# A change to a kernel

A Trainium2 kernel in Tile. Each change is traced through the code before it is run; then its result is given, and at the end why.

## The inputs

From the reference program:

~~~python
D_MODEL = 1024
BATCH = 1
SEQ = 1024
DEPTH = 1
CTX_LEN = 256
GRID_W = 64
RET_HEADS = 4
RET_DK = 128
RET_DV = 128
RET_QK = RET_HEADS * RET_DK
RET_V = RET_HEADS * RET_DV
DIFF_HEADS = 4
DIFF_HD = 64
DIFF_DV = 2 * DIFF_HD
DIFF_QK = DIFF_HEADS * 2 * DIFF_HD
DIFF_V = DIFF_HEADS * DIFF_DV
MIX_WIDTH = RET_V + DIFF_V
IN_COLS = 2 * RET_QK + 2 * RET_V + 2 * DIFF_QK + DIFF_V
D_FF = 2816
CONV_WIDTH = 3
CHUNK = 128
Q_BLOCK = 128
ROPE_BASE = 10000.0
EPS = 1e-6
GN_EPS = 1e-5
N_MOD = 6
kernel_name = "hybrid_retention_diffattn_dit_layer"
_drawn_inputs = setup_inputs
def setup_inputs(seed: int = 0) -> dict:
    key = jax.random.key(seed)
    ks = jax.random.split(key, 20)
    f32 = jnp.float32
    D = D_MODEL
    a = 5.0 + jnp.arange(RET_HEADS, dtype=f32)
    base_logit = jnp.log(2.0 ** a - 1.0)
    return {
        "x": jax.random.normal(ks[0], (BATCH, SEQ, D), f32),
        "c": jax.random.normal(ks[1], (BATCH, D), f32),
        "ctx": jax.random.normal(ks[2], (BATCH, CTX_LEN, D), f32),
        "c_ctx": jax.random.normal(ks[3], (D,), f32),
        "w_mod": jax.random.normal(ks[4], (DEPTH, D, N_MOD * D), f32) * (0.5 * D ** -0.5),
        "b_mod": jax.random.normal(ks[5], (DEPTH, N_MOD * D), f32) * 0.02,
        "norm1_g": 1.0 + 0.02 * jax.random.normal(ks[6], (DEPTH, D), f32),
        "w_in": jax.random.normal(ks[7], (DEPTH, D, IN_COLS), f32) * D ** -0.5,
        "ret_decay_logit": base_logit[None, None, :] + 0.1 * jax.random.normal(ks[8], (DEPTH, 2, RET_HEADS), f32),
        "ret_gn_g": 1.0 + 0.02 * jax.random.normal(ks[9], (DEPTH, 2, RET_V), f32),
        "diff_lambda": 0.1 * jax.random.normal(ks[10], (DEPTH, 4, DIFF_HD), f32),
        "diff_subln_g": 1.0 + 0.02 * jax.random.normal(ks[11], (DEPTH, DIFF_V), f32),
        "w_out": jax.random.normal(ks[12], (DEPTH, MIX_WIDTH, D), f32) * MIX_WIDTH ** -0.5,
        "norm2_g": 1.0 + 0.02 * jax.random.normal(ks[13], (DEPTH, D), f32),
        "w_up": jax.random.normal(ks[14], (DEPTH, D, 2 * D_FF), f32) * D ** -0.5,
        "conv_w": jax.random.normal(ks[15], (DEPTH, CONV_WIDTH, 2 * D_FF), f32) * CONV_WIDTH ** -0.5,
        "conv_b": 0.02 * jax.random.normal(ks[16], (DEPTH, 2 * D_FF), f32),
        "w_down": jax.random.normal(ks[17], (DEPTH, D_FF, D), f32) * D_FF ** -0.5,
        "final_g": 1.0 + 0.02 * jax.random.normal(ks[18], (D,), f32),
    }
def setup_inputs(seed=0):
    import zlib
    import numpy as np
    out = dict(_drawn_inputs(seed))
    spreads = {}
    factors = {'norm1_g': 6.214,
     'ret_gn_g': 8.0,
     'diff_lambda': 5.072,
     'diff_subln_g': 8.0,
     'norm2_g': 8.0,
     'conv_b': 8.0,
     'final_g': 2.903}
    for name, (base, spread) in spreads.items():
        noise = np.random.default_rng([zlib.crc32(name.encode()), seed]).standard_normal(out[name].shape)
        drawn = base * np.exp(spread * noise) if base else spread * noise
        out[name] = __import__('jax').numpy.asarray(drawn.astype(out[name].dtype))
    for name, factor in factors.items():
        out[name] = (out[name] * factor).astype(out[name].dtype)
    return out
~~~

## The kernel

This version passes the check below. Parts that the changes do not touch are left out, as marked.

~~~python
import itertools
from contextlib import ExitStack, nullcontext
import concourse.bass as bass
import concourse.tile as tile
from concourse import mybir
from concourse._compat import with_exitstack
F32 = mybir.dt.float32
F32R = mybir.dt.float32r
BF16 = mybir.dt.bfloat16
AF = mybir.ActivationFunctionType
ALU = mybir.AluOpType
AX = mybir.AxisListType
PSUM = bass.MemoryType.PSUM
DRAM = bass.MemoryType.DRAM
P = 128
D = 1024
KD = D // P
# ... lines 18 to 53 left out
OPS = dict(S="scores", M="least", E="exp", R="ratio", C="combine", T="turn", K="turned", V="values", O="out", Q="square", f="rstd", n="norm", Y="final", h="high", l="low")
# ... lines 55 to 63 left out
    ctxt: bass.AP,
    cols: bass.AP,
    rows: bass.AP,
    consts: bass.AP,
    rope: bass.AP,
    w_mod: bass.AP,
    w_mod2: bass.AP,
    w_in: bass.AP,
    w_out: bass.AP,
    w_up: bass.AP,
    w_down: bass.AP,
    out: bass.AP,
):
    nc = tc.nc
    mm = nc.tensor.matmul
    kp = ctx.enter_context(tc.tile_pool(name="kp", bufs=1))
    edge = ctx.enter_context(tc.tile_pool(name="edge", bufs=1, side="right"))
    dr = ctx.enter_context(tc.tile_pool(name="dr", bufs=1, space=DRAM))
    cl = kp.tile([P, NCOLS], F32, name="cl")
    nc.sync.dma_start(out=cl, in_=cols)
    def pad(pool, n):
        nc.vector.memset(pool.tile([P, n // 4], F32, name="pad", bufs=1), 0.0)
    pad(kp, 96)
    pad(edge, 224)
    ident = kp.tile([P, P], F32, name="ident")
    nc.sync.dma_start(out=ident, in_=consts[:, K_ID : K_ID + P])
    mhalf = kp.tile([P, 32], F32, name="mhalf")
    nc.vector.memset(mhalf, -0.5)
    ones = kp.tile([P, P], F32, name="ones")
    nc.vector.memset(ones, 1.0)
    def rsqrt(out_ap, in_ap, mul, eps, n):
        nc.vector.tensor_scalar(out=out_ap, in0=in_ap, scalar1=mul, scalar2=eps, op0=ALU.mult, op1=ALU.add)
        nc.gpsimd.tensor_tensor(out=out_ap, in0=out_ap, in1=mhalf[:, :n], op=ALU.pow)
    def in_order(start):
        last = {}
        for ins in nc.cur_bb.bb.instructions[start:]:
            if ins.engine not in FORCE:
                continue
            if ins.engine in last:
                tc.add_manual_dep(ins, last[ins.engine].name, mybir.DependencyInfo(mybir.DependencyClass.NoSync, mybir.DependencyReason.DATA), reason="order")
            last[ins.engine] = ins
    def passes(ps, lt, rt, first, last, more=False):
        lh, ll = lt
        rh, rl = rt
        mm(ps, lh, rh, start=first, stop=False, skip_group_check=more)
        mm(ps, lh, rl, start=False, stop=False, skip_group_check=more)
        mm(ps, ll, rh, start=False, stop=last, skip_group_check=more)
    rqk_d = [dr.tile([P, 2, L], F32, name=f"rqk{h}") for h in range(H)]
    kvg_d = [dr.tile([P, H, 3, 2, P], F32, name=f"kvg{g}") for g in range(NKT // 2)]
    g1_d = dr.tile([P, D], F32, name="g1d")
    g2_d = dr.tile([P, D], F32, name="g2d")
    dq_d = [dr.tile([64, 2, 2, L], F32, name=f"dq{h}") for h in range(H)]
    dk_d = [dr.tile([64, 2, 2, LK], F32, name=f"dk{h}") for h in range(H)]
    dv_d = dr.tile([LK, 512], F32, name="dvd")
    x1_d = [dr.tile([P, D], F32, name=f"x1d{t}") for t in range(NT)]
    M = NF // 2
    a_d = [[dr.tile([P, 2, 512], F32, name=f"ad{i}_{m}") for m in range(M)] for i in range(3)]
    a_d.append([dr.tile([P, 2, 512], F32, name=f"ad3_{m}") for m in range((M + 1) // 2)])
    yr_d = [dr.tile([P, 2, H, 512], F32, name=f"yrd{i}") for i in range(2)]
    m2 = kp.tile([P, 2, KD], F32, name="m2")
    nlam = kp.tile([P, 1], F32, name="nlam")
    subg = kp.tile([P, H], F32, name="subg")
    aload = ctx.enter_context(ExitStack())
    with ExitStack() as p1:
        pctx = p1.enter_context(ExitStack())
        first = ExitStack()
        xr = first.enter_context(tc.tile_pool(name="xr", bufs=1, side="right"))
        hp = p1.enter_context(tc.tile_pool(name="hp", bufs=1))
        psx = p1.enter_context(ExitStack())
        pst = psx.enter_context(tc.tile_pool(name="pst1", bufs=3, space=PSUM, side="right"))
        psl = p1.enter_context(ExitStack())
        ps_a = psl.enter_context(tc.tile_pool(name="psa1", bufs=2, space=PSUM))
        psbS = psx.enter_context(ExitStack())
        ps_b = psbS.enter_context(tc.tile_pool(name="psb1", bufs=3, space=PSUM))
        banks = dict(mm=itertools.cycle([ps_b] * 3 + [ps_a] * 2))
        def mm_tile(name):
            return next(banks["mm"]).tile([P, 512], F32, name=name, tag="mm")
        def tr_tile(shape, name):
            return next(banks["tr"]).tile(shape, F32, name=name, tag="tr")
        ev = p1.enter_context(tc.tile_pool(name="ev", bufs=2))
# ... lines 144 to 149 stand in the diff
        csil = hp.tile([P, KD, 2], F32, name="csil")
        nc.scalar.activation(csil.rearrange("p k t -> p (k t)"), cl[:, COL_C : COL_C + 16], AF.Silu)
        def split_slice(src, pool):
            raw = wr.tile([P, 2, 512], F32, name="raw")
            nc.sync.dma_start(out=raw, in_=src)
            whi = pool.tile([P, 2, 512], F32R, name="whi")
            wlo = pool.tile([P, 2, 512], F32R, name="wlo")
            nc.scalar.copy(whi, raw)
            nc.vector.tensor_tensor(out=wlo, in0=raw, in1=r32(whi), op=ALU.subtract)
            return whi, wlo
        def stream_parts(b):
            sl = []
            def more():
                kk = len(sl)
                sl.append(split_slice(w_in[b][:, 2 * kk : 2 * kk + 2, :], m2p if (b, kk) in ((5, 1), (2, 3)) else wp))
            def get(k, c0, c1):
                return tuple(t[:, k % 2, c0:c1] for t in sl[k // 2])
            return get, more
        def stream_block(b):
            get, more = stream_parts(b)
            for _ in range(KD // 2):
                more()
            return get
        rp = p1.enter_context(tc.tile_pool(name="rp", bufs=1))
        late = p1.enter_context(ExitStack())
        wr = late.enter_context(tc.tile_pool(name="wr", bufs=2))
        def lat_lhs(t, k):
            return tuple(hT[a][t // 4][:, k, (t % 4) * P : (t % 4 + 1) * P] for a in range(2))
        def ctx_lhs(t, k):
            return tuple(cT[a][:, k, t * P : (t + 1) * P] for a in range(2))
        def load_rope(kind):
            rtab = [rp.tile([P, 2, 512], F32, name=f"rtab{i}") for i in range(2)]
            for i in range(2):
                nc.sync.dma_start(out=rtab[i], in_=rope[:, kind, :, i * 512 : (i + 1) * 512])
            return rtab
        def load_kv(h, g, nm, s0):
            kv = rt.tile([P, 2, 2, P], F32, name=nm, bufs=3 + (s0 == 0))
            nc.sync.dma_start(out=kv, in_=kvg_d[g][:, h, s0 : s0 + 2])
            return kv
        def kvg_row(s):
            return lambda c: kvg_d[c // 2][:, :, s, c % 2, :]
        def dv_row(c):
            return dv_d[c * P : (c + 1) * P, :].rearrange("p (h e) -> p h e", h=H)
        class Pair:
            def __init__(self, n):
                self.h, self.g = divmod(n, NT // 2)
                self.qk = rt.tile([P, 2, 2, P], F32, name="qk")
                nc.sync.dma_start(out=self.qk, in_=rqk_d[self.h][:, :, 2 * self.g * P : (2 * self.g + 2) * P].rearrange("p i (s l) -> p i s l", s=2))
            def score(self):
                kv = load_kv(self.h, self.g + 1, "kvo", 1)
                self.v, self.sg = kv[:, 0], kv[:, 1]
                over = [P, 2, 2, P]
                self.qq = rt.tile(over, F32, name="qq")
                nc.gpsimd.tensor_tensor(out=self.qq, in0=self.qk[:, 0].unsqueeze(2).to_broadcast(over), in1=qd[:, self.h].unsqueeze(1).to_broadcast(over), op=ALU.mult)
                pc = tr_tile([P, 2, P], "pc2")
                for s in range(2):
                    mm(pc[:, s, :], self.qk[:, 1, s, :], self.qk[:, 0, s, :], start=True, stop=True)
                self.sc = rt.tile(over, F32, name="sc")
                nc.vector.tensor_tensor(out=self.sc, in0=pc.unsqueeze(2).to_broadcast(over), in1=dec[:, self.h].unsqueeze(1).to_broadcast(over), op=ALU.mult)
            def output(self, s):
                if s == 0:
                    self.po = tr_tile([P, 2, 2, P], "po")
                for d in range(2):
                    mm(self.po[:, s, d, :], self.sc[:, s, d, :], self.v[:, s, :], start=True, stop=False)
                    mm(self.po[:, s, d, :], self.qq[:, s, d, :], states_at[self.h][d][:, 2 * self.g + s, :], start=False, stop=True)
            def squares(self):
                self.o = rt.tile([P, 2, 2, P], F32, name="o")
                nc.scalar.copy(self.o, self.po)
                jk = rt.tile([P, P], BF16, name="jk")
                self.ss = rt.tile([P, 4], F32, name="ss")
                for i in range(4):
                    nc.scalar.activation(jk, self.o[:, i // 2, i % 2, :], AF.Square, accum_out=self.ss[:, i : i + 1])
                nc.scalar.activation(self.ss, self.ss, AF.Identity, bias=geps)
                nc.gpsimd.tensor_tensor(out=self.ss, in0=self.ss, in1=mhalf[:, :4], op=ALU.pow)
            def gate(self):
                for i in range(4):
                    o = self.o[:, i // 2, i % 2, :]
                    nc.vector.scalar_tensor_tensor(out=o, in0=o, scalar=self.ss[:, i : i + 1], in1=gn[:, i % 2, self.h * P : (self.h + 1) * P], op0=ALU.mult, op1=ALU.mult)
                self.y = rt.tile([P, 2, P], F32, name="y")
                nc.gpsimd.tensor_tensor(out=self.y, in0=self.o[:, :, 0, :], in1=self.o[:, :, 1, :], op=ALU.add)
# ... lines 230 to 240 left out
        def states(heads):
# ... lines 242 to 250 left out
            def scaled_keys(i):
                h, d = seq[i][:2]
                ks = rt.tile([P, 2, P], F32, name="ks")
                nc.scalar.activation(ks, kvs[i][:, 0], AF.Copy, scale=kd[:, h, d : d + 1])
# ... lines 255 to 258 left out
            for i, (h, d, g, cs) in enumerate(seq):
# ... lines 260 to 267 left out
                for c in cs:
                    mm(pu[:, c, :], ks[:, c, :], kv[:, 1, c, :], start=True, stop=True)
# ... lines 270 to 321 left out
        def natural(wget, lhs, tiles, finish):
            for t in tiles:
                pt = mm_tile("pn")
                for k in range(KD):
                    passes(pt, lhs(t, k), wget(k, 0, 512), k == 0, k == KD - 1)
                    tick()
                finish(t, pt)
        def store_to(dst, func=AF.Copy, scale=1.0, c0=0, center=False):
            def fin(t, pt):
                st = ev.tile([P, 4, P], F32, name="st")
                nc.scalar.activation(st.rearrange("p h e -> p (h e)"), pt, func, scale=scale)
# ... lines 333 to 345 left out
        def rotated(pt, dst, rtab, blk, scale, col0, h, hf):
            xa = ev.tile([P, 512], F32, name="xa")
            xb = ev.tile([P, 512], F32, name="xb")
            for q in (0, 64):
                nc.scalar.activation(xb[q : q + 64, :], pt[64 - q : P - q, :], AF.Copy, scale=scale)
            cs, sn = rtab[hf][:, 0, :], rtab[hf][:, 1, :]
            nc.vector.scalar_tensor_tensor(out=xa, in0=pt, scalar=scale, in1=cs, op0=ALU.mult, op1=ALU.mult)
# ... lines 353 to 368 left out
        def transposed(wget, dst, rtab, blk, scale, col0, order, nat=False):
            todo = None
            for h, hf in order:
                pt = mm_tile("pl")
                for k in range(KD):
                    passes(pt, wget(k, h * P, (h + 1) * P), tuple(hT[a][hf][:, k, :] for a in range(2)), k == 0, k == KD - 1)
# ... lines 375 to 377 left out
                xa = rotated(pt, dst, rtab, blk, scale, col0, h, hf)
# ... lines 379 to 403 left out
        def turned_sums(i, acc):
            if i in (0, 3):
                dst = g1_d if i == 0 else g2_d
                for n in range(2):
                    pg = pst.tile([P, 512], F32, name="pg", tag="tr")
                    mm(pg, ones, acc[:, n * 512 : (n + 1) * 512], start=True, stop=True)
                    st = ev.tile([P, 512], F32, name="st")
                    nc.scalar.copy(st, pg)
                    nc.sync.dma_start(out=dst[:, n * 512 : (n + 1) * 512], in_=st)
            else:
                pg = pst.tile([P, KD, 2], F32, name="pg2", tag="tr")
                for d in range(KD):
                    mm(pg[:, d, :], acc[:, d * P : (d + 1) * P], ones[:, 0:2], start=True, stop=True)
                if i == 1:
                    nc.vector.tensor_copy(m2[:, 0, :], pg[:, :, 0])
                else:
                    nc.vector.tensor_scalar(out=m2[:, 1, :], in0=pg[:, :, 0], scalar1=1.0, scalar2=None, op0=ALU.add)
                    nc.vector.tensor_tensor(out=m2[:, 1, :], in0=m2[:, 1, :], in1=cl[:, COL_N2 : COL_N2 + KD], op=ALU.mult)
        by_head = [(h, hf) for h in range(H) for hf in range(2)]
        m2c = p1.enter_context(ExitStack())
        with ExitStack() as p0:
            xp = p0.enter_context(tc.tile_pool(name="xp", bufs=1))
            cz = xp.tile([P, KD, 32], F32, name="cz")
            nc.gpsimd.memset(cz, 0.0)
            nc.vector.tensor_copy(cz[:, :, 0:2], csil)
            fold = xp.tile([P, 2], F32, name="fold")
            nc.vector.tensor_tensor(out=fold, in0=ident[:, 0:2], in1=ident[:, 32:34], op=ALU.add)
            for g in (64, 96):
                nc.vector.tensor_tensor(out=fold, in0=fold, in1=ident[:, g : g + 2], op=ALU.add)
            bsc = xp.tile([P, KD], F32, name="bsc", bufs=7)
            nc.vector.tensor_scalar(out=bsc, in0=cl[:, COL_BMOD + 8 : COL_BMOD + 16], scalar1=1.0, scalar2=None, op0=ALU.add)
            def mod_load(d, q):
                wt = xp.tile([P, 4, 2 * P], F32, name="wt", bufs=5)
                nc.sync.dma_start(out=wt, in_=w_mod[d][:, 4 * q : 4 * q + 4, :])
                wts[d, q] = wt
            def mod_part(d, q):
                wt = wts.pop((d, q))
                for g in range(4):
                    mm(mods[32 * g : 32 * g + 32, d % 2], cz[:, 4 * q + g, :], wt[:, g, :], start=(q == 0), stop=(q == 1))
            def mod_row(d):
                rws[d] = xp.tile([P, 2 * P], F32, name="rw", bufs=2)
                nc.scalar.copy(rws[d], mods[:, d % 2])
            def mod_sums(d):
                rw = rws.pop(d)
                pm = pst.tile([P, 2, 2], F32, name="pm", tag="tr")
                for j in range(2):
                    mm(pm[:, j, :], rw[:, j * P : (j + 1) * P], fold, start=True, stop=True)
                nc.vector.tensor_scalar(out=mcol[:, d, 1, :], in0=pm[:, 1, :], scalar1=bsc[:, d : d + 1], scalar2=cl[:, COL_N1 + d : COL_N1 + d + 1], op0=ALU.add, op1=ALU.mult)
                nc.vector.tensor_scalar(out=mcol[:, d, 0, :], in0=pm[:, 0, :], scalar1=cl[:, COL_BMOD + d : COL_BMOD + d + 1], scalar2=None, op0=ALU.add)
            def square(xt, col):
                sq = xp.tile([P, D], BF16, name="sq", bufs=1)
                nc.scalar.activation(sq, xt, AF.Square, accum_out=sm[:, col : col + 1])
            def power(col):
                rsqrt(sm[:, col : col + 1], sm[:, col : col + 1], 1.0 / D, EPS, 1)
            def scale(xt, col, c0=0, c1=D):
                nc.vector.tensor_scalar(out=xt[:, c0:c1], in0=xt[:, c0:c1], scalar1=sm[:, col : col + 1], scalar2=None, op0=ALU.mult)
            def modulate(tiles, d, who, hi, lo):
                n = len(tiles) * P
                pt = pst.tile([P, 512], F32, name="pt", tag="tr")
                for i, t in enumerate(tiles):
                    nc.tensor.transpose(pt[:, i * P : (i + 1) * P], t[:, d * P : (d + 1) * P], ident)
                sh = mcol[:, d, 0, who : who + 1]
                a = mcol[:, d, 1, who : who + 1]
                nc.scalar.activation(hi, pt[:, :n], AF.Identity, scale=a, bias=sh)
                tmp = xp.tile([P, 512], F32, name="tmp", bufs=2)
                nc.vector.tensor_scalar(out=tmp[:, :n], in0=pt[:, :n], scalar1=a, scalar2=sh, op0=ALU.mult, op1=ALU.add)
                eng = nc.gpsimd if d % 2 else nc.vector
                eng.tensor_tensor(out=lo, in0=tmp[:, :n], in1=r32(hi), op=ALU.subtract)
            mods, wts, rws = mm_tile("pr").rearrange("p (a b) -> p a b", a=2), {}, {}
            part = [mm_tile("pn") for _ in range(4)]
            sl, raws, xc = [], [], []
            xs1 = [xp.tile([P, D], F32, name=f"xs1_{t}") for t in range(4)]
            def wget(k, c0, c1):
                return tuple(t[:, k % 2, c0:c1] for t in sl[k // 2])
            def w_load(kk, n=1):
                raws.append(wr.tile([P, 2, 512], F32, name="raw"))
                for i in range(0, 2, 2 // n):
                    nc.sync.dma_start(out=raws[-1][:, i : i + 2 // n], in_=w_in[6][:, 2 * kk + i : 2 * kk + i + 2 // n, :])
            def w_split(i0=0, i1=2):
                if i0 == 0:
                    sl.append(tuple(wp.tile([P, 2, 512], F32R, name=nm) for nm in ("whi", "wlo")))
                hi, lo = (t[:, i0:i1] for t in sl[-1])
                raw = raws[len(sl) - 1][:, i0:i1]
# ... lines 487 to 510 stand in the diff
            mod_load(2, 0)
            turn_over(4)
            mod_part(0, 0)
            turn_over(10)
            square(xs0[0], 2)
            square(xs0[1], 3)
            power(2)
            power(3)
            scale(xs0[0], 2)
            square(xs0[2], 4)
            mod_part(0, 1)
            mod_load(2, 1)
            w_load(1)
            turn_over(2)
            mod_row(0)
            power(4)
            scale(xs0[1], 3)
            square(xs0[3], 5)
            mod_sums(0)
            turn_over(4)
            scale(xs0[2], 4)
            power(5)
            w_split(0, 1)
            scale(xs0[3], 5, 0, 2 * P)
            latents(0, 0)
            mod_part(1, 0)
            mod_part(1, 1)
            mod_row(1)
            mod_load(3, 0)
            mod_load(3, 1)
            scale(xs0[3], 5, 2 * P, D)
            w_split(1, 2)
            for k in range(KD):
                part_products((0, 1), k)
                if k == 0:
                    mod_sums(1)
                    latents(0, 1)
                if k < 2:
# ... lines 549 to 557 stand in the diff
                if n < KD:
                    for q in range(2):
                        mod_load(n, q)
                if k in (0, 2):
                    w_load(2 + k // 2)
                part_products((2, 3), k)
                if k + 2 < KD:
                    mod_sums(k + 2)
                    latents(0, k + 2)
                    if 0 < k < 5:
                        for q in range(2):
                            mod_part(k + 3, q)
                        mod_row(k + 3)
                if k in (0, 2, 4):
# ... lines 572 to 582 stand in the diff
                    cT.extend(cp.tile([P, KD, LC], F32R, name=f"cT{a}") for a in range(2))
# ... lines 584 to 605 stand in the diff
                if t == 4 and k in (3, 5):
                    i = (k - 3) // 2
                    square(xc[i], i)
                    power(i)
                if t == 4 and k in (5, 7):
                    i = (k - 5) // 2
                    scale(xc[i], i)
                if t == 5 and k % 2:
                    context(k - 1)
                    context(k)
            for t in (4, 5):
                pt = mm_tile("pn")
                for k in range(KD):
                    passes(pt, lat_lhs(t, k), wget(k, 0, 512), k == 0, k == KD - 1)
                    between(t, k)
                store(t, pt)
            in_order(begin)
        rc = late.enter_context(tc.tile_pool(name="rc", bufs=1))
        gn = rc.tile([P, 2, 512], F32, name="gn")
        lg = rc.tile([P, 8], F32, name="lg")
        dec = rc.tile([P, H, 2, P], F32, name="dec")
        qd = rc.tile([P, H, 2, P], F32, name="qd")
        kd = rc.tile([P, H, 2], F32, name="kd")
        cd = rc.tile([P, 8], F32, name="cd")
        geps = rc.tile([P, 1], F32, name="geps")
        nc.vector.memset(geps, GN_EPS * P)
        m2p = m2c.enter_context(tc.tile_pool(name="m2p", bufs=1))
        pad(m2p, 128)
        rtab = load_rope(1)
        natural(wget, lat_lhs, range(6, NT), store)
        natural(wget, ctx_lhs, range(NTC), store_to(dv_row))
        wg = stream_block(5)
        beside(modulations2(), 37 / 156)
        transposed(wg, dk_d, rtab, 32, 1.0, LC, by_head[:1])
        for h in range(H):
            pt = mm_tile("pc")
            for k in range(KD):
                passes(pt[:, :LC], wg(k, h * P, (h + 1) * P), tuple(cT[a][:, k, :] for a in range(2)), k == 0, k == KD - 1)
            split_store(pt[:, :LC], dk_d[h][:, :, :, 0:LC])
        transposed(wg, dk_d, rtab, 32, 1.0, LC, by_head[1:])
        with tc.tile_pool(name="rc0", bufs=1) as r0:
            lp = r0.tile([P, 4, 64], F32, name="lp")
            nc.sync.dma_start(out=lp.rearrange("p a b -> p (a b)"), in_=rows[0, R_LAM : R_LAM + 256].partition_broadcast(P))
            nc.sync.dma_start(out=lg, in_=rows[0, R_DEC : R_DEC + 8].partition_broadcast(P))
            mk = r0.tile([P, 2, P], F32, name="mk")
            for dst, c0, n in ((dec, K_REL, H * 2 * P), (qd, K_Q, H * 2 * P), (mk, K_M, 2 * P)):
                nc.sync.dma_start(out=dst, in_=consts[:, c0 : c0 + n].rearrange("p (h d l) -> p h d l", d=2, l=P) if dst is not mk else consts[:, c0 : c0 + n].rearrange("p (d l) -> p d l", d=2))
            nc.sync.dma_start(out=kd, in_=consts[:, K_K : K_K + 2 * H].rearrange("p (h d) -> p h d", d=2))
            nc.sync.dma_start(out=gn, in_=rows[0, R_GN : R_GN + 1024].rearrange("(d e) -> d e", d=2).partition_broadcast(P))
            lpm = r0.tile([P, 2, 64], F32, name="lpm")
            nc.vector.tensor_tensor(out=lpm, in0=lp[:, 0:4:2, :], in1=lp[:, 1:4:2, :], op=ALU.mult)
            ls = r0.tile([P, 2], F32, name="ls")
            nc.vector.tensor_reduce(out=ls, in_=lpm, axis=AX.X, op=ALU.add)
            nc.scalar.activation(ls, ls, AF.Exp)
            nc.vector.tensor_scalar(out=nlam, in0=ls[:, 1:2], scalar1=ls[:, 0:1], scalar2=LAMBDA_INIT, op0=ALU.subtract, op1=ALU.subtract)
            nc.vector.tensor_scalar(out=subg, in0=cl[:, COL_SUB : COL_SUB + H], scalar1=(1.0 - LAMBDA_INIT) * SQP, scalar2=None, op0=ALU.mult)
            ez = r0.tile([P, 8], F32, name="ez")
            zz = r0.tile([P, 8], F32, name="zz")
            z2 = r0.tile([P, 8], F32, name="z2")
            acc = r0.tile([P, 8], F32, name="acc")
            nc.vector.tensor_scalar(out=ez, in0=lg, scalar1=-1.0, scalar2=None, op0=ALU.mult)
            nc.vector.tensor_tensor(out=ez, in0=ez, in1=lg, op=ALU.min)
            nc.scalar.activation(ez, ez, AF.Exp)
            nc.vector.tensor_scalar(out=zz, in0=ez, scalar1=2.0, scalar2=None, op0=ALU.add)
            nc.vector.reciprocal(zz, zz)
            nc.vector.tensor_tensor(out=zz, in0=zz, in1=ez, op=ALU.mult)
            nc.vector.tensor_tensor(out=z2, in0=zz, in1=zz, op=ALU.mult)
            nc.vector.memset(acc, 1.0 / 19.0)
            for m in range(17, 0, -2):
                nc.vector.tensor_tensor(out=acc, in0=acc, in1=z2, op=ALU.mult)
                nc.vector.tensor_scalar(out=acc, in0=acc, scalar1=1.0 / m, scalar2=None, op0=ALU.add)
            nc.vector.tensor_tensor(out=acc, in0=acc, in1=zz, op=ALU.mult)
            nc.vector.tensor_scalar(out=lg, in0=lg, scalar1=0.0, scalar2=None, op0=ALU.min)
            nc.vector.scalar_tensor_tensor(out=lg, in0=acc, scalar=-2.0, in1=lg, op0=ALU.mult, op1=ALU.add)
            nc.vector.tensor_scalar(out=gn, in0=gn, scalar1=SQP, scalar2=None, op0=ALU.mult)
            nc.scalar.activation(cd, lg, AF.Exp, scale=float(P))
            for h in range(H):
                for d in range(2):
                    l1 = lg[:, d * H + h : d * H + h + 1]
                    nc.scalar.activation(dec[:, h, d, :], dec[:, h, d, :], AF.Exp, scale=l1)
                    nc.vector.tensor_tensor(out=dec[:, h, d, :], in0=dec[:, h, d, :], in1=mk[:, d, :], op=ALU.mult)
                    nc.scalar.activation(qd[:, h, d, :], qd[:, h, d, :], AF.Exp, scale=l1)
                    nc.scalar.activation(kd[:, h, d : d + 1], kd[:, h, d : d + 1], AF.Exp, scale=l1)
        wg = stream_block(2)
        natural(wg, ctx_lhs, range(NTC), store_to(kvg_row(1), center=True))
        natural(wg, lat_lhs, range(NT), store_to(kvg_row(1), c0=NTC, center=True))
        wg = stream_block(1)
        natural(wg, ctx_lhs, range(NTC), store_to(kvg_row(0), scale=RET_SCALE))
        beside(iter(()), 0.0)
        pctx.close()
        m2c.close()
        rtab = load_rope(0)
        rtx = p1.enter_context(ExitStack())
        rt = rtx.enter_context(tc.tile_pool(name="rt", bufs=2, side="right"))
        transposed(wg, [q[:, 1] for q in rqk_d], rtab, 64, RET_SCALE, 0, by_head, True)
        wg = stream_block(3)
        psbS.close()
        psb2 = psx.enter_context(ExitStack())
        tr2 = psb2.enter_context(tc.tile_pool(name="tr2", bufs=2, space=PSUM))
        mm2 = psb2.enter_context(tc.tile_pool(name="mm2", bufs=1, space=PSUM))
        banks.update(mm=itertools.cycle([ps_a, ps_a, mm2]), tr=itertools.cycle([pst] * 3 + [tr2] * 2))
        beside(states((0, 1)), 21 / 62, 0.7)
        natural(wg, lat_lhs, range(NT), store_to(kvg_row(2), func=AF.Silu, c0=NTC))
        wg = stream_block(0)
        beside(outputs(), 1.35, -18.0)
        transposed(wg, [q[:, 0] for q in rqk_d], rtab, 64, 1.0, 0, by_head)
        rtab = load_rope(1)
        wg = stream_block(4)
        transposed(wg, dq_d, rtab, 32, -DIFF_SCALE, 0, by_head[:-TAIL])
        beside(iter(()), 0.0)
        rtx.close()
        late.close()
        psx.close()
        banks["mm"] = itertools.repeat(ps_a)
# ... lines 720 to 724 left out
        class Unit:
# ... lines 726 to 731 left out
            def scores(self, m):
                self.pa[m] = pss[m].tile([P, 1536], F32, name="pA")
                qs = slice(self.qt % 4 * P, (self.qt % 4 + 1) * P)
                for c0, c1 in ((0, 512), (512, 1024), (1024, LK)):
                    for i in range(2):
                        mm(self.pa[m][:, c0:c1], self.q[:, m, i, qs], self.k[:, m, c0:c1], start=(i == 0), stop=(i == 1))
            def least(self, m):
                nc.vector.tensor_reduce(out=self.mt[:, m : m + 1], in_=self.pa[m][:, :LK], axis=AX.X, op=ALU.min)
            def exp(self, m):
                self.p[m] = alp.tile([P, LK], F32, name=f"p{m}")
                nc.scalar.activation(self.p[m], self.pa[m][:, :LK], AF.Exp, scale=-1.0, bias=self.mt[:, m : m + 1], accum_out=self.s[:, m : m + 1])
# ... lines 743 to 757 left out
            def values(self, g):
                if g == 0:
                    self.pv = psa.tile([P, P], F32, name="pv", tag="s", bufs=2)
                for c in range(4 * g, min(4 * g + 4, NKT)):
                    mm(self.pv, self.aT[:, c, :], self.v[:, c, :], start=(c == 0), stop=(c == NKT - 1))
# ... lines 763 to 765 left out
            def square(self):
                self.ss = at.tile([P, 1], F32, name="ssa")
                jk = at.tile([P, P], BF16, name="jka")
                nc.scalar.activation(jk, self.o, AF.Square, accum_out=self.ss)
                self.e = at.tile([P, 1], F32, name="e")
                nc.gpsimd.tensor_tensor(out=self.e, in0=self.s[:, 0:1], in1=self.s[:, 0:1], op=ALU.mult)
# ... lines 772 to 774 left out
            def norm(self):
                nc.scalar.activation(self.o, self.o, AF.Copy, scale=self.ss)
            def final(self):
                self.hi, self.lo = (yT[a][self.qt // 4][:, H + self.h, self.qt % 4 * P : (self.qt % 4 + 1) * P] for a in range(2))
                self.py = psa.tile([P, P], F32, name="pty", tag="s", bufs=2)
                nc.tensor.transpose(self.py, self.o, ident)
            def high(self):
                nc.scalar.activation(self.hi, self.py, AF.Copy, scale=self.gain)
            def low(self):
                nc.vector.scalar_tensor_tensor(out=self.lo, in0=self.py, scalar=self.gain, in1=r32(self.hi), op0=ALU.mult, op1=ALU.subtract)
# ... lines 785 to 817 left out
        transposed(wg, dq_d, rtab, 32, -DIFF_SCALE, 0, by_head[-TAIL:])
# ... lines 819 to 873 left out
    wop = ctx_r.enter_context(tc.tile_pool(name="wop", bufs=6, side="right"))
    psA = ctx_r.enter_context(tc.tile_pool(name="psA", bufs=4, space=PSUM))
    def split_op(src):
        hi = wop.tile([P, 4, P], F32R, name="whi")
        lo = wop.tile([P, 4, P], F32R, name="wlo")
        nc.scalar.copy(hi, src)
        nc.vector.tensor_tensor(out=lo, in0=src, in1=r32(hi), op=ALU.subtract)
        return hi, lo
# ... lines 882 to 885 left out
    def product(ps, op, tt, first):
        hi, lo = op
        for k in range(4):
            passes(ps, (hi[:, k, :], lo[:, k, :]), (tt[0][:, k, :], tt[1][:, k, :]), first and k == 0, k == 3, not first)
# ... lines 890 to 910 left out
    def turned(hf, d, raw, on_act):
# ... lines 912 to 914 left out
        if on_act:
            nc.scalar.activation(raw, pt, AF.Identity, scale=m2[:, 1, d : d + 1], bias=m2[:, 0, d : d + 1])
# ... lines 917 to 941 left out
    with ExitStack() as p3:
        ps = p3.enter_context(tc.tile_pool(name="ps3", bufs=2, space=PSUM))
        for n in range(2):
# ... lines 945 to 947 left out
            for t in range(NT):
                pt = ps.tile([P, 512], F32, name="po3", tag="mm")
                for k in range(KD):
                    passes(pt, tuple(yT[a][t // 4][:, k, t % 4 * P : (t % 4 + 1) * P] for a in range(2)), sl[k], k == 0, k == KD - 1)
# ... lines 952 to 1043 left out
    with ExitStack() as p4:
        up = p4.enter_context(tc.tile_pool(name="up", bufs=2, side="right", reuse_waits="tile"))
        def conv(u, idx):
            w = [cl[:, COL_CW + i * 44 + idx : COL_CW + i * 44 + idx + 1] for i in range(3)]
            t = up.tile([P, L], F32, name="tconv", bufs=4)
            nc.scalar.activation(t, u, AF.Identity, scale=w[1], bias=cl[:, COL_CB + idx : COL_CB + idx + 1])
# ... lines 1050 to 1055 left out
        def down_operands(j, g):
            m, odd = divmod(j, 2)
            lo, hi = g[:, :512], g[:, 512:]
            eng = nc.gpsimd if j >= NF - 2 else nc.sync
            eng.dma_start(out=a_d[0][m][:, odd, :], in_=lo)
            if not odd:
                s34 = up.tile([P, 2, 512], F32, name="s34", bufs=1)
                nc.vector.tensor_tensor(out=s34[:, 0, :], in0=lo, in1=hi, op=ALU.subtract)
                held.update(lo=lo, hi=hi, s34=s34)
                return
            eng.dma_start(out=a_d[3][m // 2][:, m % 2, :], in_=hi)
            s21 = up.tile([P, 2, 512], F32, name="s21", bufs=1)
            nc.vector.tensor_tensor(out=s21[:, 1, :], in0=held["hi"], in1=hi, op=ALU.add)
            nc.vector.tensor_tensor(out=s21[:, 0, :], in0=s21[:, 1, :], in1=held["lo"], op=ALU.subtract)
            eng.dma_start(out=a_d[1][m], in_=s21)
            nc.vector.tensor_tensor(out=held["s34"][:, 1, :], in0=lo, in1=s21[:, 0, :], op=ALU.subtract)
# ... lines 1072 to 1128 left out
        def split1(src):
            hi, lo = split_op(src.rearrange("p (a b) -> p a b", b=P))
            return flat(hi), flat(lo)
        def step(pd, a, b, first, last, more=False, ts=range(4)):
            for t in ts:
                passes(pd[t], tuple(g[:, t * P : (t + 1) * P] for g in a), b, first, last, more)
# ... lines 1135 to 1148 left out
    with ExitStack() as p5:
# ... lines 1150 to 1230 left out
        for m in range(M):
# ... lines 1232 to 1235 left out
            hi, lo = resident(F32R), resident(F32R)
            nc.scalar.copy(hi, W[m, 1, 0])
            less(lo, W[m, 1, 0], r32(hi))
            T4s.append((hi, lo))
# ... lines 1240 to 1256 left out
        for t in range(4):
# ... lines 1258 to 1262 left out
            nc.scalar.activation(acc[r][:, C:], acc[r][:, C:], AF.Copy, scale=sm4[:, r, 0:1])
            nc.sync.dma_start(out=out[r * P : (r + 1) * P, C:], in_=acc[r][:, C:])
            scaled(r, 0, C)
def shape_constants():
# ... lines 1267 to 1279 left out
    for kind, hd in ((0, 128), (1, 64)):
        nf = hd // 4
        inv = np.power(f(10000.0), -np.arange(nf, dtype=f) / f(nf)).astype(f)
# ... lines 1283 to 1333 left out
~~~

## The check

Each version is built for the chip and then run in the instruction-level simulator with its race detector on. The run must end, and the outputs must be finite and agree with the reference within bounds. A version can fail by a data race, a semaphore race, a deadlock, NaN or inf, wrong values, a read of memory that it has not written, or a refusal by the build. The simulator fills memory that was never written with NaN and refuses most reads of bytes that still belong to an earlier tile. Tile gives a tile its slot at its first write; tiles of one tag take their slots in the order in which the code first writes them, while other ready work may be reordered; a deadlock over slots is found when the kernel is built.

## Change 1, to the kernel above

~~~diff
--- before.py
+++ after.py
@@ -144,6 +144,8 @@
         wp = p1.enter_context(tc.tile_pool(name="wp", bufs=5))
         hT = [[hp.tile([P, KD, 512], F32R, name=f"hT{a}{i}") for i in range(2)] for a in range(2)]
         xs0 = [xr.tile([P, D], F32, name=f"xs{t}") for t in range(4)]
+        for t in range(4):
+            nc.scalar.dma_start(out=xs0[t], in_=x[t * P : (t + 1) * P, :])
         cT = []
         sm = hp.tile([P, 16], F32, name="sm")
         mcol = hp.tile([P, KD, 2, 2], F32, name="mcol")
@@ -487,24 +489,29 @@
                 nc.scalar.copy(hi, raw)
                 nc.vector.tensor_tensor(out=lo, in0=raw, in1=r32(hi), op=ALU.subtract)
             def load_row(t):
-                nc.sync.dma_start(out=xs0[t] if t < 4 else xs1[t - 4], in_=x[t * P : (t + 1) * P, :])
+                nc.sync.dma_start(out=xs1[t - 4], in_=x[t * P : (t + 1) * P, :])
             def latents(half, d):
                 modulate((xs0, xs1)[half], d, 0, hT[0][half][:, d, :], hT[1][half][:, d, :])
             def context(d):
                 modulate(xc, d, 1, cT[0][:, d, :], cT[1][:, d, :])
             def part_products(ts, k):
+                if k > 0:
+                    for t in ts:
+                        passes(part[t], lat_lhs(t, k), wget(k, 0, 512), False, k == KD - 1)
+                    return
+                hi, lo = wget(k, 0, 512)
                 for t in ts:
-                    passes(part[t], lat_lhs(t, k), wget(k, 0, 512), k == 0, k == KD - 1)
+                    mm(part[t], lat_lhs(t, k)[0], hi, start=True, stop=False)
+                    mm(part[t], lat_lhs(t, k)[0], lo, start=False, stop=False)
+                for t in ts:
+                    mm(part[t], lat_lhs(t, k)[1], hi, start=False, stop=False)
             def turn_over(n):
                 for _ in range(n):
                     mm(part[3][:, :P], ones, ones, start=True, stop=True)
             store = store_to(dv_row, c0=NTC)
             begin = len(nc.cur_bb.bb.instructions)
             mod_load(0, 0)
-            for t in range(3):
-                load_row(t)
             mod_load(0, 1)
-            load_row(3)
             w_load(0, 2)
             for q in range(2):
                 mod_load(1, q)
@@ -549,9 +556,12 @@
                     for q in range(2):
                         mod_part(k + 2, q)
                     mod_row(k + 2)
-                if k == 7:
-                    latents(1, 2)
-                    latents(1, 3)
+                if k == 5:
+                    scale(xs1[2], 8)
+                    scale(xs1[3], 9)
+                if k >= 6:
+                    latents(1, 4 * (k - 6))
+                    latents(1, 4 * (k - 6) + 1)
                 if 1 < k < 6:
                     load_row(k + 2)
                 n = k + 4
@@ -572,11 +582,16 @@
                     w_split()
                 if k == 3:
                     square(xs1[0], 6)
+                    square(xs1[1], 7)
                     power(6)
+                    power(7)
                 if k == 4:
-                    square(xs1[1], 7)
                     scale(xs1[0], 6)
-                    power(7)
+                    scale(xs1[1], 7)
+                    square(xs1[2], 8)
+                    square(xs1[3], 9)
+                    power(8)
+                    power(9)
                 if k == 5:
                     first.close()
                     cp = pctx.enter_context(tc.tile_pool(name="cp", bufs=1, side="right"))
@@ -584,22 +599,12 @@
                     for t in range(NTC):
                         xc.append(xp.tile([P, D], F32, name="xc", tag="wt", bufs=5))
                         nc.sync.dma_start(out=xc[t], in_=ctxt[t * P : (t + 1) * P, :])
-                    square(xs1[2], 8)
-                    scale(xs1[1], 7)
-                    power(8)
-                    square(xs1[3], 9)
-                    scale(xs1[2], 8)
-                    power(9)
-                    scale(xs1[3], 9)
                 if k >= 6:
-                    latents(1, 4 * (k - 6))
-                    latents(1, 4 * (k - 6) + 1)
+                    latents(1, 4 * (k - 6) + 2)
+                    latents(1, 4 * (k - 6) + 3)
             for t in range(2):
                 store(t, part[t])
             def between(t, k):
-                if (t, k) == (4, 0):
-                    latents(1, 6)
-                    latents(1, 7)
                 if (t, k) == (4, 1):
                     for i in (2, 3):
                         store(i, part[i])
~~~

### Trace

1. The diff, in order.
 - Four `nc.scalar.dma_start` loads of `x` rows 0 to 511 into `xs0[0..3]` are added, before `begin`.
 - `load_row` now serves only `xs1[t - 4]`.
 - `part_products` splits its k = 0 work: high·high and high·low for both tiles, then low·high. It touches PSUM tiles `part[0..3]`.
 - `load_row(t)` for t = 0..2 and `load_row(3)` are removed.
 - `scale(xs1[2], 8)` and `scale(xs1[3], 9)` move to the head section of k = 5. The latents of half 1 move to k = 6 and 7, two calls at the head and two at the tail.
 - The squares and powers of columns 7, 8 and 9 move earlier, to k = 3 and k = 4.
 - The old k = 5 block of squares, powers and scales is removed, and so are `latents(1, 6)` and `latents(1, 7)` in `between`.

2. The new loads of `xs0`. Each tile is `[P, D]`, 128 rows of 1024 fp32, and `x[t * P : (t + 1) * P, :]` has the same shape for t = 0..3. There is no cast and the destination is SBUF, so a DMA from the ACT queue is legal; the Trainium skill's DMA page counts ACT as an HWDGE issuer. The tiles are bound on the line just above. The first printed reader is `square(xs0[0], 2)`, which is traced after the loads, so the tile dependency makes it wait for the data. The loads stand before `begin`, so `in_order(begin)` does not chain them, but the data edge needs no such chain.

3. Does any call still ask `load_row` for t < 4? The calls `load_row(t)` over `range(3)` and `load_row(3)` are gone. The remaining call is `load_row(k + 2)` under `if 1 < k < 6`, which gives t = 4, 5, 6, 7 at k = 2, 3, 4, 5, hence `xs1[0]`, `xs1[1]`, `xs1[2]`, `xs1[3]`. No negative index arises. These four trips are the only printed writers that fill `xs1`, which is used again below.

4. `part_products` at k = 0. `wget(0, 0, 512)` returns half 0 of `sl[0]`, written by `w_split(0, 1)`; `lat_lhs(t, 0)` reads `hT[a][0][:, 0, ...]`, written by `latents(0, 0)`. Both come before the loop. For ts = (0, 1) the order is part[0] high·high with start, part[0] high·low, the same for part[1], then low·high for part[0] and part[1].

5. Could one start flag clear another group's bits? The tiles `[P, 512]` F32 fill 2 KiB, one bank each. The cycle `[ps_b] * 3 + [ps_a] * 2` gives `mods`, part[0] and part[1] the three slots of `ps_b`, and part[2] and part[3] the two of `ps_a`. The PSUM page of the Trainium skill confines the clear to the bank that holds the output, so part[0] keeps its bits when part[1] starts. `turn_over` writes `part[3][:, :P]` earlier, and part[3]'s own start at k = 0 clears that. For k > 0, `passes(..., False, k == KD - 1)` accumulates and stops at k = 7. The sum has the same three products per k as before.

6. The moved half-1 transposes. At k = 6 the head issues d = 0, 1 and the tail d = 2, 3; at k = 7 the head issues d = 4, 5 and the tail d = 6, 7. All eight columns of `hT[a][1]` are written once, before tiles 4 and 5 read them, so removing the calls from `between` and the old k = 7 pair leaves no hole. `first.close()` at k = 5 still follows `latents(0, 7)`, the last reader of `xs0`, which is issued at k = 5 because k + 2 = 7.

7. The statistics of `xs1`, trip by trip. A trip runs its head (`if k < 2`, then `if k == 5`, `if k >= 6`), then `if 1 < k < 6: load_row(k + 2)`, then the rest, and near its end the blocks `if k == 3`, `if k == 4`, `if k == 5`.
 - k = 2: `load_row(4)` fills `xs1[0]`.
 - k = 3: `load_row(5)` fills `xs1[1]`. The tail squares `xs1[0]` into column 6 and `xs1[1]` into column 7. Both are loaded by then.
 - k = 4: `load_row(6)` fills `xs1[2]`. The tail scales `xs1[0]` and `xs1[1]` with columns 6 and 7, which have had their powers taken. It then runs `square(xs1[2], 8)`, which follows its load, and `square(xs1[3], 9)`.
 - k = 5: the head runs `scale(xs1[2], 8)` and `scale(xs1[3], 9)`, and only after these does `load_row(7)` fill `xs1[3]`.

8. Who writes `xs1[3]` before `square(xs1[3], 9)` at k = 4? The tile is created by `xs1 = [xp.tile([P, D], F32, name=f"xs1_{t}") for t in range(4)]`, with no write. `load_row(7)` needs k + 2 = 7, so k = 5, a trip later. The diff prints all the changed regions of this loop, and no earlier call loads that row. In the version before, `square(xs1[3], 9)` stood in the k = 5 tail, after that same load; moving it one trip earlier passed over the load.

9. Could dependency tracking repair it by placing the load first? Tile orders accesses as traced: the later DMA is a write after the read, so it is made to wait for the read, never moved ahead. The ACTIVATE with `accum_out=sm[:, 9:10]` therefore reads 1024 unwritten columns on all 128 partitions. Since a tile gets its slot at its first write, this tile has not even a slot at that read.

10. What would follow if the read were let through? Column 9 would be NaN, `scale(xs1[3], 9)` would read unwritten bytes as well, and `load_row(7)` would then replace the tile with raw unnormalised rows. `modulate` for half 1 would take tokens 896 to 1023 without their norm factor. So values would be wrong too, but the unwritten read is met first.

11. The remaining places. `context` and the `xc` loads keep their order: squares of `xc` run at t = 4 and scales at t = 4, k = 5 and 7. The DMA target `xs1[3]` is in SBUF and is not otherwise shared. Nothing further shows.

12. Weighing. The PSUM split, the ACT-queue loads and the moved latents hold. The read of `xs1[3]` at k = 4 comes before its only load at k = 5 on every schedule, so it ranks first, ahead of any NaN or wrong value it would lead to. The forecast is a read of memory that was never written, met at `square(xs1[3], 9)`.

Verdict before the run: it reads memory that it has not written, or goes out of bounds (chance of passing: 3 in 100).

### Result

The version read memory that it had not written, or went out of bounds.

~~~text
RuntimeError: Attempt to read data for sbuf tensor xs1_3_210 (id: 32) accessed memory that's uninitialized
~~~

## Trying a fix

Step 8 found this fault. The message's `xs1_3` is `xs1[3]`, still unwritten when `square(xs1[3], 9)` reads it at k = 4, because its only load, `load_row(7)`, comes at k = 5. Moving the row loads one trip earlier keeps the moved statistics.

~~~diff
--- before.py
+++ after.py
@@ -563,6 +563,6 @@
                     latents(1, 4 * (k - 6))
                     latents(1, 4 * (k - 6) + 1)
-                if 1 < k < 6:
-                    load_row(k + 2)
+                if 0 < k < 5:
+                    load_row(k + 3)
                 n = k + 4
                 if n < KD:
~~~

Trips 1 to 4 now load rows 4 to 7, each into its own fresh tile. Row 7 arrives in trip 4 ahead of its square in that trip's tail and its scale at k = 5; the other rows also precede their squares. No tile or byte is added, and the loads wait for no earlier reader. The remaining risk is a second fault in the reordered transposes or statistics that the unwritten read hid. Chance of passing: 88 in 100.

The patched version passed the check.

The run confirms that the read of unwritten `xs1[3]` is gone and that no second fault shows in the reordered code; the patched version was not run on a chip. The patch cures the fault: the row is loaded before its statistic is taken. It gives up no part of the change, only the old place of the four row loads. Rows 4 to 6 moved as well, though only row 7 needed it.

## Why change 1 failed

The rule is the check's: most reads of memory that was never written are refused, this `square`'s among them, and a load that stands later in the code does not serve an earlier read. Before the change, the square and the scale of `xs1[3]` both stood in the tail of k = 5, after that trip's load.

A chip would be harmed too (not run): the order in the code takes the statistic from stale bytes, scales those, then loads raw rows over them.

The trace in hindsight. The forecast was right, and by the real cause. Step 8 decided it, on the trip table of step 7; recounted, both hold, and the patched version, which moves only the loads, passed.

Step 9's "has not even a slot at that read" is not something the message shows, which reports a read of an SBUF tensor with uninitialized memory; the read was met in the simulator, in a version that had been built. Step 9's point about order, that the later load is not moved ahead of the read, fits the result.

Step 10's raw rows for tokens 896 to 1023 follow from the code but were not seen in a run. Steps 5 and 6 on banks and transposes recount correctly. The failing run does not test them; the patched version keeps those lines and passed.

To carry over. When a read of a tile moves to an earlier place in an unrolled loop, work out the trip in which each tile's load is issued, and its place in that trip, the last index included, and compare it with the new place of every reader.
